# A change to a kernel

A Trainium2 kernel in raw Bass. Each change is traced through the code before it is run; then its result is given, and at the end why.

## The inputs

From the reference program:

~~~python
D_MODEL = 2048
BATCH = 1
SEQ = 512
DEPTH = 1
DEC_BATCH = 8
DEC_SEQ = 1
PAST_LEN = 2048
PAGE_SIZE = 128
N_HEADS = 16
N_KV_HEADS = 2
HEAD_DIM = 64
GROUP = N_HEADS // N_KV_HEADS
ATTN_WIDTH = N_HEADS * HEAD_DIM
KV_WIDTH = N_KV_HEADS * HEAD_DIM
WINDOW = 128
BLOCK = WINDOW
ROPE_THETA = 10000.0
CONV_WIDTH = D_MODEL // 2
CONV_K = 3
D_FF = 5632
PLE_DIM = 256
RMS_EPS = 1e-6
IN_COLS = ATTN_WIDTH + 2 * KV_WIDTH + 3 * CONV_WIDTH + 2 * D_MODEL
kernel_name = "hybrid_swa_sink_shortconv_convffn_step"
_drawn_inputs = setup_inputs
def setup_inputs(seed: int = 0) -> dict:
    key = jax.random.key(seed)
    ks = jax.random.split(key, 26)
    f32 = jnp.float32
    def nrm(k, shape, scale=1.0):
        return jax.random.normal(k, shape, f32) * scale
    def gain(k):
        return 1.0 + 0.05 * jax.random.normal(k, (DEPTH, D_MODEL), f32)
    return {
        "x_prompt": nrm(ks[0], (BATCH, SEQ, D_MODEL)),
        "x_sample": nrm(ks[1], (DEC_BATCH, DEC_SEQ, D_MODEL)),
        "state_attn_k": nrm(ks[2], (DEPTH, DEC_BATCH, WINDOW, N_KV_HEADS, HEAD_DIM)),
        "state_attn_v": nrm(ks[3], (DEPTH, DEC_BATCH, WINDOW, N_KV_HEADS, HEAD_DIM)),
        "state_conv": nrm(ks[4], (DEPTH, DEC_BATCH, CONV_K - 1, CONV_WIDTH)),
        "state_ffn_conv": nrm(ks[5], (DEPTH, DEC_BATCH, CONV_K - 1, D_FF)),
        "p_prompt": nrm(ks[6], (DEPTH, BATCH, SEQ, PLE_DIM)),
        "p_sample": nrm(ks[7], (DEPTH, DEC_BATCH, DEC_SEQ, PLE_DIM)),
        "norm_mix_pre": gain(ks[8]),
        "norm_mix_post": gain(ks[9]),
        "norm_ffn_pre": gain(ks[10]),
        "norm_ffn_post": gain(ks[11]),
        "w_in": nrm(ks[12], (DEPTH, D_MODEL, IN_COLS), D_MODEL ** -0.5),
        "attn_sinks": nrm(ks[13], (DEPTH, N_HEADS), 0.5),
        "conv_w": nrm(ks[14], (DEPTH, CONV_K, CONV_WIDTH), CONV_K ** -0.5),
        "w_attn_branch": nrm(ks[15], (DEPTH, ATTN_WIDTH, D_MODEL), ATTN_WIDTH ** -0.5),
        "w_conv_branch": nrm(ks[16], (DEPTH, CONV_WIDTH, D_MODEL), CONV_WIDTH ** -0.5),
        "b_gate": nrm(ks[17], (DEPTH, 2, D_MODEL), 0.02),
        "w_o": nrm(ks[18], (DEPTH, D_MODEL, D_MODEL), D_MODEL ** -0.5),
        "w_ffn_up": nrm(ks[19], (DEPTH, D_MODEL, 2 * D_FF), D_MODEL ** -0.5),
        "ffn_conv_w": nrm(ks[20], (DEPTH, CONV_K, D_FF), CONV_K ** -0.5),
        "ffn_conv_b": nrm(ks[21], (DEPTH, D_FF), 0.02),
        "w_ffn_down": nrm(ks[22], (DEPTH, D_FF, D_MODEL), D_FF ** -0.5),
        "w_ple": nrm(ks[23], (DEPTH, PLE_DIM, D_MODEL), PLE_DIM ** -0.5),
        "w_ple_gate": nrm(ks[24], (DEPTH, D_MODEL, D_MODEL), D_MODEL ** -0.5),
    }
def setup_inputs(seed=0):
    import zlib
    import numpy as np
    out = dict(_drawn_inputs(seed))
    spreads = {}
    factors = {'attn_sinks': 8.0, 'b_gate': 8.0, 'ffn_conv_b': 5.062}
    for name, (base, spread) in spreads.items():
        noise = np.random.default_rng([zlib.crc32(name.encode()), seed]).standard_normal(out[name].shape)
        drawn = base * np.exp(spread * noise) if base else spread * noise
        out[name] = __import__('jax').numpy.asarray(drawn.astype(out[name].dtype))
    for name, factor in factors.items():
        out[name] = (out[name] * factor).astype(out[name].dtype)
    return out
~~~

## The kernel

This version passes the check below. Parts that the changes do not touch are left out, as marked.

~~~python
from contextlib import ExitStack
import concourse.bass as bass
from concourse import mybir
import numpy as np
P = 128
D = 2048
KD = D // P
TP, TS = 512, 8
T = TP + TS
HALF = T // 2
HD, NH, NKV, GRP = 64, 16, 2, 8
KA = NH * HD // P
FF = 5632
KF = FF // P
CH = 4
# ... lines 16 to 18 left out
BLK = 128
NB = TP // BLK
EPS = 1e-6
SCALE = HD ** -0.5
Q_KV = 0
Q_Q = 2
Q_CONV = Q_Q + KA
# ... lines 26 to 32 left out
M_Q = 2
M_CONV = M_Q + KA
# ... lines 35 to 40 left out
C_CONVW = 4 * KD
C_BGATE = C_CONVW + 3 * KA
C_FCONVW = C_BGATE + 2 * KD
C_FCONVB = C_FCONVW + 3 * KF
NCHAN = C_FCONVB + KF
def build(nc, wstream, x_in, p_in, chan_in, sinkp_in, sinks_in, cstate_in, fstate_in, kcache_in,
# ... lines 47 to 50 left out
    ds = bass.ds
    with ExitStack() as ctx:
# ... lines 53 to 60 left out
        XB = T * 4
# ... lines 62 to 67 left out
        h_hi = at("h_hi", [P, KD, T], r_hhi, f32r)
        h_lo = at("h_lo", [P, KD, T], r_hlo, f32r)
        x_sb = at("x_sb", [P, KD, T], r1)
        a_hi = at("a_hi", [P, KA, T], r1, f32r)
        a_lo = at("a_lo", [P, KA, T], r1 + KA * XB, f32r)
        q_sb = at("q_sb", [P, KA, T], r1 + KA * XB)
        b_hi = at("b_hi", [P, KA, T], r2, f32r)
        b_lo = at("b_lo", [P, KA, T], r2 + KA * XB, f32r)
# ... lines 76 to 83 left out
        rope_in = [sub(f"rope_in{i}", [P, T]) for i in range(2)]
# ... lines 85 to 87 left out
        k_cache = sub("k_cache", [P, TS, BLK])
        v_cache = sub("v_cache", [P, TS, P])
        assert o[0] <= r2 + KD * XB
        o[0] = r3
        SR = 3 * 32 + GRP
        ss_sb = sub("ss_sb", [SR, TS // 2, BLK])
        pTs_sb = sub("pTs_sb", [P, TS // 2, SR])
# ... lines 95 to 100 left out
        s_sb = sub("s_sb", [P, 8, 2 * BLK])
        pT_sb = sub("pT_sb", [P, 4, 4 * BLK])
        q_blk = sub("q_blk", [P, KA, BLK])
        k_blk = sub("k_blk", [P, 2 * BLK])
        v_blk = sub("v_blk", [P, 2, P])
        mask_blk = sub("mask_blk", [P, 2 * BLK])
        c_sb = sub("c_sb", [P, T])
        zb = sub("zb", [P, T + 2])
        cv = sub("cv", [P, T])
        bt = sub("bt", [P, T])
# ... lines 111 to 124 left out
        chan = sub("chan", [P, NCHAN])
        ident = sub("ident", [P, P])
        rotm = sub("rotm", [P, P])
        ones = sub("ones", [P, P])
        rstd = sub("rstd", [P, T])
        sinkp = sub("sinkp", [P, NH])
        sinks = sub("sinks", [P, 1])
        cs_s = sub("cs_s", [P, KA, TS])
        fs_s = sub("fs_s", [P, KF, TS])
        ctail = sub("ctail", [P, KA, TS + 2])
        ftail = sub("ftail", [P, KF, TS + 2])
        small = sub("small", [P, 6, 8])
# ... lines 137 to 140 left out
        rstd2 = sub("rstd2", [P, T])
# ... lines 142 to 163 left out
        pair = [ctx.enter_context(nc.psum_tensor(f"pair{i}", [P, 2, 512], f32)) for i in range(4)]
        bank = [pair[2][:, 0, :], pair[2][:, 1, :], pair[3][:, 0, :], pair[3][:, 1, :]]
# ... lines 166 to 175 left out
        acc_free = sem("acc_free")
# ... lines 177 to 182 left out
        mask_ready = sem("mask_ready")
# ... lines 184 to 195 left out
        pool_set = sem("pool_set")
        rope_rot = sem("rope_rot")
        rope_sin = sem("rope_sin")
        rope_cos = sem("rope_cos")
        rope_done = sem("rope_done")
        v_turned = sem("v_turned")
        v_stored = sem("v_stored")
        v_placed = sem("v_placed")
        k_placed = sem("k_placed")
        ss_ready = sem("ss_ready")
# ... lines 206 to 208 left out
        ss_prob = sem("ss_prob")
        ss_turned = sem("ss_turned")
        ss_copied = sem("ss_copied")
        ss_out = sem("ss_out")
        ss_hi = sem("ss_hi")
        staged_qk = sem("staged_qk")
        staged_v = sem("staged_v")
        s_ready = sem("s_ready")
        m_ready = sem("m_ready")
        e_ready = sem("e_ready")
        prob_ready = sem("prob_ready")
        pT_ready = sem("pT_ready")
        pT_act = sem("pT_act")
        pT_dve = sem("pT_dve")
        pv_ready = sem("pv_ready")
        a_hi_ready = sem("a_hi_ready")
        a_ready = sem("a_ready")
        b_hi_ready = sem("b_hi_ready")
        b_ready = sem("b_ready")
# ... lines 228 to 248 left out
        def wait_alone(eng, semaphore, value):
            eng.wait_ge(semaphore, value)
            eng.sem_inc(passed, 1)
        block = ctx.enter_context(nc.Block())
        @block.sync
        def _(sp):
            sp.dma_start(chan[:, :], chan_in).then_inc(chan_ready, 16)
# ... lines 256 to 270 left out
            with sp.Fori(1, NQ) as q:
                for g in range(4):
                    sp.wait_ge(lo_ready, 4 * q + (g - 3))
                    sp.dma_start(w_raw[:, g, :],
                                 wstream[ds(q, 1), g, :, :].rearrange("a p n -> (a p) n"))\
                      .then_inc(raw_ready[g], 16)
            sp.wait_ge(copy_done, 64)
        @block.tensor
        def _(pe):
            def products(acc, slot, kk, rhi, rlo, k, start, stop):
                w = slice(kk * P, kk * P + P)
                for wt, r, first, last in ((w_hi, rhi, True, False), (w_hi, rlo, False, False),
                                           (w_lo, rhi, False, True)):
                    for h in range(2):
                        mm = pe.matmul(pair[acc][:, h, 0:HALF], wt[:, slot, w],
# ... lines 286 to 292 stand in the diff
                    pe.wait_ge(lo_ready, 4 * q + (g + 1))
                    for kk in range(4):
                        if wait_rows:
                            if rows == 0 and isinstance(q, int):
                                pe.wait_ge(rhs_ready, 4 * g + kk + 1)
                            elif kk == 0:
                                pe.wait_ge(rhs_ready, rows + 4 * g + 4)
# ... lines 300 to 305 stand in the diff
                    mm = pe.matmul(pair[2][:, h, 0:HALF], ones[:, :],
                                   sqacc[:, h * HALF:(h + 1) * HALF], start=True, stop=True)
                mm.then_inc(sum_ready, 1)
            def rotate(r, src):
                pe.wait_ge(acc_free, rope_tile(r))
                if not (isinstance(r, int) and r == 0):
                    pe.wait_ge(rope_sin, r)
                for h in range(2):
                    mm = pe.matmul(pair[3][:, h, 0:HALF], rotm[:, :],
                                   src[:, h * HALF:(h + 1) * HALF], start=True, stop=True)
                mm.then_inc(rope_rot, 1)
            d_tile(0, 0, 0, 0)
            pe.wait_ge(pool_set, 3)
            feature_sum(0, sqacc1)
            d_tile(1, 1, 1, 0, wait_rows=False)
            pe.wait_ge(tab_ready, 16 * 10)
            rotate(0, rope_in[0])
            pe.wait_ge(acc_free, 2)
            pe.wait_ge(inv_ready, 1)
            for b in range(NB):
                pe.transpose(bank[0][:, b * P:(b + 1) * P], vT_sb[:, b * P:(b + 1) * P], ident[:, :])
            pe.transpose(bank[1][0:TS, 0:P], vT_sb[:, TP:T], ident[:, :]).then_inc(v_turned, 1)
            def q_pair(i, first):
                for u in range(2):
                    t = 2 * i + u
                    d_tile(Q_Q + t, M_Q + t, u, 0, wait_rows=False)
                    if not (first and u == 0):
                        rotate(t, rope_in[u])
# ... lines 334 to 399 stand in the diff
                d_tile(q, m, 0, 0, wait_rows=False)
                d_tile(q + 1, m + 1, 1, 0, wait_rows=False)
                for half, (rhi, rlo, ready, n) in enumerate(
                        ((a_hi, a_lo, a_ready, 2 * NB + 1), (b_hi, b_lo, b_ready, KA))):
                    pe.wait_ge(acc_free, m + (1 + half))
                    pe.wait_ge(ready, n)
                    for g in range(2):
                        pe.wait_ge(lo_ready, 4 * q + (9 + 2 * half + g))
                        for kk in range(4):
                            mm = products(half, 2 * half + g, kk, rhi, rlo, 4 * g + kk,
                                          g == 0 and kk == 0, g == 1 and kk == 3)
                        mm.then_inc(w_used, 1)
            with pe.Fori(0, KD // 2) as i:
                for u in range(2):
                    d_tile(Q_O + 2 * i + u, M_O + 2 * i + u, u, KD)
# ... lines 415 to 420 left out
            def up_first():
                pe.wait_ge(acc_free, M_FFN - 1)
                for k in range(KD):
# ... lines 424 to 426 left out
                    mm = products(0, k // 4, k % 4, h_hi, h_lo, k, k == 0, k == KD - 1)
                    if k % 4 == 3:
                        mm.then_inc(w_used, 1)
                    pe.wait_ge(xsq_ready, k + 1)
                    for h in range(2):
                        mm = pe.matmul(pair[2][:, h, 0:HALF], ones[:, :],
                                       sq_b[k % 2][:, h * HALF:(h + 1) * HALF],
                                       start=(k == 0), stop=(k == KD - 1))
                    mm.then_inc(xsq_summed, 1)
            def down(c):
                with pe.Fori(0, KD // 4) as j:
                    for g in range(4):
                        pe.wait_ge(acc_free, M_FFN + M_CHUNK * c + 4 * j + (2 * CH + g - 1))
                        pe.wait_ge(lo_ready, 4 * (Q_FFN + Q_CHUNK * c + j) + (8 * CH + g + 1))
                        for kk in range(CH):
                            if g == 0:
                                pe.wait_ge(f_ready, CH * c + (kk + 1))
                            mm = products(g % 2, g, kk, f_hi, f_lo, kk, kk == 0, kk == CH - 1)
                        mm.then_inc(w_used, 1)
# ... lines 446 to 454 left out
            pe.wait_ge(acc_free, M_GATE)
            pe.wait_ge(p_split, KP)
            for mt in range(KD):
                acc = (0, 1, 3)[mt % 3]
# ... lines 459 to 464 left out
                for kk in range(KP):
                    mm = products(acc, (mt // 2) % 4, 2 * (mt % 2) + kk, p_hi, p_lo, kk,
                                  kk == 0, kk == KP - 1)
                mm.then_inc(w_used if mt % 2 else ple_done, 1)
# ... lines 469 to 473 left out
        def _(act):
            def hi(q, slots=range(4)):
                for g in slots:
                    act.wait_ge(raw_ready[g], 16 * q + 16)
                    if not (isinstance(q, int) and q == 0):
                        act.wait_ge(w_used, 4 * q + (g - 3))
                    nc.scalar.activation(w_hi[:, g, :], w_raw[:, g, :], ACT.Copy)\
                      .then_inc(hi_ready, 1)
            def root(n):
                act.wait_ge(inv_ready, n + 1)
                src = (nv_a, nv_b, nv_b, nv_c)[n]
                nc.scalar.activation(rstd[:, :], src[:, :], ACT.Sqrt).then_inc(rstd_ready, 1)
            def scale_square_x(k, u):
                nc.scalar.activation(h_hi[:, ds(k, 1), :].rearrange("p a t -> p (a t)"),
                                     x_sb[:, ds(k, 1), :].rearrange("p a t -> p (a t)"), ACT.Copy,
                                     scale=chan[:, ds(C_MIXPRE + k, 1)]).then_inc(rhs_hi, 1)
                if not (isinstance(k, int) and k < 2):
                    wait_alone(act, sq_added, k)
                nc.scalar.activation(sq_a[u][:, :], x_sb[:, ds(k, 1), :].rearrange("p a t -> p (a t)"),
                                     ACT.Square).then_inc(sq_ready, 1)
            hi(0, [0])
            act.wait_ge(chan_ready, 16)
            for part, (k0, k1) in enumerate(X_PARTS):
                if part > 2:
                    hi(0, [k0 // 4])
                act.wait_ge(in_ready[part], 16)
                if k1 - k0 < 4:
                    for k in range(k0, k1):
                        scale_square_x(k, k % 2)
                else:
                    with act.Fori(0, 2) as i:
                        for u in range(2):
                            scale_square_x(k0 + 2 * i + u, u)
            hi(1)
            root(0)
# ... lines 509 to 514 stand in the diff
                nc.scalar.activation(ss_sb[r:r + GRP, :, :],
                                     bank[2][r:r + GRP, :].rearrange("p (n s) -> p n s", n=TS // 2),
                                     ACT.Copy, scale=SCALE).then_inc(ss_scaled, 1)
            act.wait_ge(ss_shift, 2)
# ... lines 519 to 551 stand in the diff
                q = Q_MERGE + 3 * i
                hi(q + 1)
                for j, gate in enumerate((ga_sb, gb_sb)):
                    wait_alone(act, acc_free, M_MERGE + 4 * i + (j + 1))
                    nc.scalar.activation(gate[:, :], gate[:, :], ACT.Sigmoid,
                                         bias=chan[:, ds(C_BGATE + KD * j + i, 1)])\
                      .then_inc(gate_out, 1)
                    if j == 0:
                        hi(q + 2)
                then(q)
            warm(ACT.Sigmoid)
            with act.Fori(0, KD - 1) as i:
                gates(i, lambda q: hi(q + 3))
            def split_merged(q):
                for g in range(4):
                    hi(q + 3, [g])
                    for k in range(4 * g, 4 * g + 4):
                        act.wait_ge(merged_ready, k + 1)
                        nc.scalar.activation(h_hi[:, k, :], merged[:, k, :], ACT.Copy)\
# ... lines 571 to 573 left out
            with act.Fori(0, KD // 2) as i:
                for u in range(2):
                    m = 2 * i + u
                    hi(Q_O + 1 + m)
                    act.wait_ge(acc_free, M_O + m + 1)
# ... lines 579 to 582 left out
            def square_new_x(i, first):
                for u in range(2):
                    k = 2 * i + u
                    wait_alone(act, x_new, k + 1)
                    nc.scalar.activation(h_hi[:, ds(k, 1), :].rearrange("p a t -> p (a t)"),
                                         x_sb[:, ds(k, 1), :].rearrange("p a t -> p (a t)"), ACT.Copy,
                                         scale=chan[:, ds(C_FFNPRE + k, 1)]).then_inc(rhs_hi, 1)
# ... lines 590 to 596 left out
            def up(c, t, first=False):
# ... lines 598 to 602 left out
                nc.scalar.activation(ge[:, :], fcv[:, :], ACT.Gelu_apprx_tanh,
                                     bias=chan[:, ds(C_FCONVB + CH * c + t, 1)])\
                  .then_inc(gelu_ready, 1)
                hi(q + 2, range(3))
                wait_alone(act, acc_free, M_FFN + M_CHUNK * c + 2 * t + 2)
                nc.scalar.activation(f_hi[:, ds(t, 1), :].rearrange("p a t -> p (a t)"),
                                     ft[:, :], ACT.Copy).then_inc(f_hi_ready, 1)
                hi(q + 2, [3])
            def down(c, last=False):
                with act.Fori(0, KD // 4) as j:
                    for g in range(4):
                        hi(Q_FFN + Q_CHUNK * c + j + (2 * CH + 1), [g])
                        if last:
                            wait_alone(act, acc_free, M_GATE - KD + 1 + 4 * j + g)
# ... lines 617 to 624 left out
            for k in range(KP):
                nc.scalar.activation(p_hi[:, k, :], p_raw[:, k, :], ACT.Copy).then_inc(p_split_hi, 1)
# ... lines 627 to 679 left out
        def _(dve):
            class Steps:
                base, k = 0, 0
                def at(self, base):
                    self.base, self.k = base, 0
                def done(self, ins):
                    ins.then_inc(dve_step, 1)
                    self.k += 1
                def wait(self):
                    dve.wait_ge(dve_step, self.base + self.k)
            st = Steps()
            def lo(q, slots=range(4)):
                for g in slots:
                    dve.wait_ge(hi_ready, 4 * q + (g + 1))
                    dve.tensor_tensor(w_lo[:, g, :], w_raw[:, g, :], w_hi[:, g, :].bitcast(f32),
                                      ALU.subtract).then_inc(lo_ready, 1)
            def complete(q):
                dve.wait_ge(w_used, 4 * q + 4)
            def scaled(dst, acc, by=rstd):
                return dve.tensor_tensor(two(dst), both(acc), two(by[:, :]), ALU.mult)
            def invert(n):
# ... lines 701 to 708 left out
                st.wait()
                dve.reciprocal(dst[:, :], dst[:, :]).then_inc(inv_ready, 1)
            def row(t_, k):
                return t_[:, ds(k, 1), :].rearrange("p a t -> p (a t)")
            def h_low(k, gain, count):
                dve.wait_ge(rhs_hi, count)
                dve.scalar_tensor_tensor(out=row(h_lo, k), in0=row(x_sb, k),
                                         scalar=chan[:, ds(gain + k, 1)],
                                         in1=row(h_hi, k).bitcast(f32),
                                         op0=ALU.mult, op1=ALU.subtract).then_inc(rhs_ready, 1)
# ... lines 719 to 731 left out
            for nb, wcol, state, dst in ((KA, C_CONVW, cst_sb, cs_s), (KF, C_FCONVW, fst_sb, fs_s)):
                st.wait()
# ... lines 734 to 738 left out
                st.wait()
# ... lines 740 to 745 left out
            scaled(rope_in[0][:, :], 0).then_inc(acc_free, 1)
            st.done(dve.tensor_tensor(rstd2[:, :], rstd[:, :], rstd[:, :], ALU.mult))
            def sine(r):
                dve.wait_ge(rope_rot, r + 1)
                if not (isinstance(r, int) and r == 0):
                    dve.wait_ge(rope_done, r)
                dve.tensor_tensor(two(rope_s[:, :]), both(3), two(sin[:, :]), ALU.mult)\
                   .then_inc(rope_sin, 1)
            lo(2)
            complete(1)
            scaled(vT_sb[:, :], 1).then_inc(acc_free, 1)
            sine(0)
            dve.wait_ge(v_turned, 1)
            st.done(dve.tensor_copy(v_tok[:, 1:NB + 1, :], bank[0].rearrange("p (b s) -> p b s", b=NB)))
            dve.tensor_copy(v_new[:, :], bank[1][0:TS, 0:P]).then_inc(v_stored, 1)
            def q_pair(i, first):
                for u in range(2):
                    t = 2 * i + u
                    lo(Q_Q + 1 + t)
                    complete(Q_Q + t)
                    dve.wait_ge(rope_done, t if not first else max(t, 1))
                    scaled(rope_in[(u + 1) % 2][:, :], u).then_inc(acc_free, 1)
                    if not (first and u == 0):
                        sine(t)
            q_pair(0, True)
            with dve.Fori(1, KA // 2) as i:
                q_pair(i, False)
# ... lines 773 to 778 stand in the diff
                st.done(dve.tensor_scalar(ss_sb[r:r + GRP, :, :],
                                          bank[0][r:r + GRP, :].rearrange("p (n s) -> p n s", n=TS // 2),
                                          SCALE, None, ALU.mult))
            st.wait()
            dve.wait_ge(ss_scaled, 2)
            sm = small[0:SR, :, 0:TS // 2]
            st.done(dve.tensor_reduce(sm[:, 0, :], ss_sb[:, :, :], AX.X, ALU.max))
            st.wait()
            st.done(dve.tensor_scalar(sm[:, 0, :], sm[:, 0, :], sinks[0:SR, :], None, ALU.max))
            st.wait()
            dve.tensor_scalar(sm[:, 1, :], sm[:, 0, :], -1.0, sinks[0:SR, :], ALU.mult, ALU.add)\
               .then_inc(ss_shift, 1)
            def per_row(col):
# ... lines 792 to 797 stand in the diff
            st.done(dve.tensor_tensor(sm[:, 3, :], sm[:, 3, :], sm[:, 2, :], ALU.add))
            st.wait()
            st.done(dve.reciprocal(sm[:, 4, :], sm[:, 3, :]))
# ... lines 801 to 806 stand in the diff
               .then_inc(ss_copied, 1)
            dve.wait_ge(ss_hi, 1)
# ... lines 809 to 889 stand in the diff
                dve.wait_ge(rhs_hi, KD + k + 1)
                dve.tensor_tensor(h_lo[:, k, :], merged[:, k, :], h_hi[:, k, :].bitcast(f32),
                                  ALU.subtract).then_inc(rhs_ready, 1)
            def gates(i, last=False):
                q = Q_MERGE + 3 * i
                for j, gate in enumerate((ga_sb, gb_sb)):
                    lo(q + (1 + j))
                    complete(q + j)
                    scaled(gate[:, :], j).then_inc(acc_free, 1)
                for j, (gate, part) in enumerate(((ga_sb, ma_sb), (gb_sb, mb_sb))):
                    for g in range(2 * j, 2 * j + 2):
                        lo(q + 3, [g])
                        if last:
                            for k in range(4 * g, 4 * g + 4 if g < 3 else 4 * g):
                                m_low(k)
                    dve.wait_ge(gate_out, 2 * i + (j + 1))
                    dve.wait_ge(w_used, 4 * q + (10 + 2 * j))
                    scaled(part[:, :], j, gate).then_inc(acc_free, 1)
                dve.wait_ge(acc_free, M_MERGE + 4 * i + 4)
# ... lines 909 to 915 left out
            with dve.Fori(0, KD // 2) as i:
                for u in range(2):
# ... lines 918 to 920 left out
                    dve.tensor_copy(two(row(y_sb, m)), both(u)).then_inc(acc_free, 1)
# ... lines 922 to 952 left out
            PERT = 5
            def up(c, t, start, first=False):
# ... lines 955 to 957 left out
                if first:
# ... lines 959 to 961 left out
                    dve.wait_ge(pool_set, 6)
                st.at(start + PERT * tile)
                complete(q)
                scaled(fzb[:, 2:T + 2], 0).then_inc(acc_free, 1)
                lo(q + 1, [3])
                dve.wait_ge(acc_free, M_FFN + M_CHUNK * c + 2 * t + 1)
# ... lines 968 to 1015 left out
            base = start + PERT * KF
# ... lines 1017 to 1049 left out
        def _(pool):
            def row(t_, k):
                return t_[:, ds(k, 1), :].rearrange("p a t -> p (a t)")
# ... lines 1053 to 1142 left out
def kernel(**inputs):
# ... lines 1144 to 1175 left out
    chan = np.concatenate([cols(v["norm_mix_pre"]), cols(v["norm_mix_post"]),
# ... lines 1177 to 1179 left out
    sk = v["attn_sinks"][0].reshape(NKV, 2, 4)
    sinkp = np.broadcast_to(sk.transpose(1, 0, 2).reshape(1, NH), (P, NH))
# ... lines 1182 to 1239 left out
~~~

## The check

Each version is built for the chip and then run in the instruction-level simulator with its race detector on. The run must end, and the outputs must be finite and agree with the reference within bounds. A version can fail by a data race, a semaphore race, a deadlock, NaN or inf, wrong values, a read of memory that it has not written, or a refusal by the build. The simulator fills memory that was never written with NaN and refuses most reads of bytes that still belong to an earlier tile. The race detector takes semaphore waits and drains, with what follows from them, as order. Queue order serves between TensorE's matmuls and transposes, except in the row-tile case below; on another engine it does not order a compute instruction's write after an earlier compute instruction's read, whatever the distance. It also counts as data races, when nothing orders them, two engines on one PSUM bank and 32-partition quadrant, reads included; two matmuls from different row tiles of one tiling mode into one bank and quadrant; and two Pool instructions in which different Q7 cores both read or both write the same 16 partitions, the cores being counted from each operand's start partition. A wait on an engine's compute instruction covers its earlier compute instructions. Most reads of SBUF or PSUM bytes last written under another tensor's name are refused, padding included.

## Change 1, to the kernel above

~~~diff
--- before.py
+++ after.py
@@ -286,7 +286,7 @@
                                        r[:, k, h * HALF:(h + 1) * HALF],
                                        start=start and first, stop=stop and last)
                 return mm
-            def d_tile(q, m, acc, rows, wait_rows=True, rhi=h_hi, rlo=h_lo):
+            def d_tile(q, m, acc, rows, wait_rows=True, rhi=h_hi, rlo=h_lo, between={}):
                 if not (isinstance(m, int) and m < 2):
                     pe.wait_ge(acc_free, m - 1)
                 for g in range(4):
@@ -300,6 +300,8 @@
                         mm = products(acc, g, kk, rhi, rlo, 4 * g + kk,
                                       g == 0 and kk == 0, g == 3 and kk == 3)
                     mm.then_inc(w_used, 1)
+                    if g in between:
+                        between[g]()
             def feature_sum(n, sqacc):
                 pe.wait_ge(sq_added, 16 * n + 17)
                 for h in range(2):
@@ -334,66 +336,85 @@
             q_pair(0, True)
             with pe.Fori(1, KA // 2) as i:
                 q_pair(i, False)
-            rotate(KA, rope_in[KA % 2])
-            pe.wait_ge(rope_done, KA + 1)
-            pe.wait_ge(k_placed, 1)
-            pe.wait_ge(v_stored, 1)
-            pe.wait_ge(rope_sin, KA + 1)
-            for g in range(NKV):
-                for n in range(TS):
-                    r = 32 * (2 * g + n % 2)
-                    mm = pe.matmul(bank[2 * g][r:r + GRP, (n // 2) * P:(n // 2 + 1) * P],
-                                   q_sb[HD * g:HD * g + HD, :, TP + n],
-                                   k_cache[HD * g:HD * g + HD, n, :], start=True, stop=True)
-                mm.then_inc(ss_ready, 1)
-            pe.wait_ge(ss_prob, 1)
-            for n in range(TS // 2):
-                mm = pe.transpose(bank[1][:, n * SR:(n + 1) * SR], ss_sb[:, n, :],
-                                  ident[0:SR, 0:SR])
-            mm.then_inc(ss_turned, 1)
-            pe.wait_ge(ss_copied, 1)
-            pe.wait_ge(v_placed, 16)
-            for g in range(NKV):
-                for n in range(TS):
-                    r = 32 * (2 * g + n % 2)
-                    mm = pe.matmul(bank[0][HD * g:HD * g + HD, n * TS:(n + 1) * TS],
-                                   v_cache[:, n, HD * g:HD * g + HD], pTs_sb[:, n // 2, r:r + GRP],
-                                   start=True, stop=True)
-            mm.then_inc(ss_out, 1)
-            with pe.Fori(0, NB) as i:
-                for u in range(2):
-                    q = Q_CONV + 6 * i + 3 * u
-                    m = M_CONV + 6 * i + 3 * u
-                    pe.wait_ge(staged_qk, 2 * i + 2)
-                    for j in (1, 2, 3, 0):
-                        if j == 0:
-                            pe.wait_ge(a_ready, 2 * i + (u + 1))
-                        g, th = j // 2, j % 2
-                        for v in range(2):
-                            mm = pe.matmul(bank[j][:, v * 256:(v + 1) * 256],
-                                           q_blk[HD * g:HD * g + HD, 4 * u + 2 * th + v, :],
-                                           k_blk[HD * g:HD * g + HD, :], start=True, stop=True)
-                        mm.then_inc(s_ready, 1)
-                    d_tile(q, m, (3 * u) % 2, 0, wait_rows=False)
-                    d_tile(q + 1, m + 1, (3 * u + 1) % 2, 0, wait_rows=False)
-                    pe.wait_ge(prob_ready, 2 * i + (u + 1))
-                    for g in range(NKV):
-                        for j in range(2):
-                            for t in range(4):
-                                mm = pe.transpose(bank[2 * g + j][:, t * P:(t + 1) * P],
-                                                  s_sb[:, 4 * g + t, j * P:(j + 1) * P],
-                                                  ident[:, :])
-                            mm.then_inc(pT_ready, 1)
-                    d_tile(q + 2, m + 2, (3 * u + 2) % 2, 0, wait_rows=False)
-                    pe.wait_ge(staged_v, i + 1)
-                    pe.wait_ge(pT_act, 4 * i + (2 * u + 2))
-                    pe.wait_ge(pT_dve, 4 * i + (2 * u + 2))
-                    for g in range(NKV):
-                        for j in range(2):
-                            mm = pe.matmul(bank[0][HD * g:HD * g + HD, :],
-                                           v_blk[:, j, HD * g:HD * g + HD],
-                                           pT_sb[:, 2 * g + j, :], start=(j == 0), stop=(j == 1))
-                    mm.then_inc(pv_ready, 1)
+            def sample_scores():
+                pe.wait_ge(rope_done, KA + 1)
+                pe.wait_ge(k_placed, 1)
+                pe.wait_ge(v_stored, 1)
+                pe.wait_ge(rope_sin, KA + 1)
+                for g in range(NKV):
+                    for n in range(TS):
+                        r = 32 * (2 * g + n % 2)
+                        mm = pe.matmul(bank[2 * g][r:r + GRP, (n // 2) * P:(n // 2 + 1) * P],
+                                       q_sb[HD * g:HD * g + HD, :, TP + n],
+                                       k_cache[HD * g:HD * g + HD, n, :], start=True, stop=True)
+                    mm.then_inc(ss_ready, 1)
+            def sample_turn():
+                pe.wait_ge(ss_prob, 1)
+                for n in range(TS // 2):
+                    mm = pe.transpose(bank[1][:, n * SR:(n + 1) * SR], ss_sb[:, n, :],
+                                      ident[0:SR, 0:SR])
+                mm.then_inc(ss_turned, 1)
+            def sample_values():
+                pe.wait_ge(ss_copied, 1)
+                pe.wait_ge(v_placed, 16)
+                for g in range(NKV):
+                    for n in range(TS):
+                        r = 32 * (2 * g + n % 2)
+                        mm = pe.matmul(bank[0][HD * g:HD * g + HD, n * TS:(n + 1) * TS],
+                                       v_cache[:, n, HD * g:HD * g + HD], pTs_sb[:, n // 2, r:r + GRP],
+                                       start=True, stop=True)
+                mm.then_inc(ss_out, 1)
+            def scores(i, u):
+                pe.wait_ge(staged_qk, 2 * i + 2)
+                for j in (1, 2, 3, 0):
+                    if j == 0:
+                        pe.wait_ge(a_ready, 2 * i + (u + 1))
+                    g, th = j // 2, j % 2
+                    for v in range(2):
+                        mm = pe.matmul(bank[j][:, v * 256:(v + 1) * 256],
+                                       q_blk[HD * g:HD * g + HD, 4 * u + 2 * th + v, :],
+                                       k_blk[HD * g:HD * g + HD, :], start=True, stop=True)
+                    mm.then_inc(s_ready, 1)
+            def turn(i, u):
+                pe.wait_ge(prob_ready, 2 * i + (u + 1))
+                for g in range(NKV):
+                    for j in range(2):
+                        for t in range(4):
+                            mm = pe.transpose(bank[2 * g + j][:, t * P:(t + 1) * P],
+                                              s_sb[:, 4 * g + t, j * P:(j + 1) * P],
+                                              ident[:, :])
+                        mm.then_inc(pT_ready, 1)
+            def values(i, u):
+                pe.wait_ge(staged_v, i + 1)
+                pe.wait_ge(pT_act, 4 * i + (2 * u + 2))
+                pe.wait_ge(pT_dve, 4 * i + (2 * u + 2))
+                for g in range(NKV):
+                    for j in range(2):
+                        mm = pe.matmul(bank[0][HD * g:HD * g + HD, :],
+                                       v_blk[:, j, HD * g:HD * g + HD],
+                                       pT_sb[:, 2 * g + j, :], start=(j == 0), stop=(j == 1))
+                mm.then_inc(pv_ready, 1)
+            d_tile(Q_CONV, M_CONV, 0, 0, wait_rows=False,
+                   between={0: lambda: rotate(KA, rope_in[KA % 2]), 2: sample_scores})
+            d_tile(Q_CONV + 1, M_CONV + 1, 1, 0, wait_rows=False,
+                   between={1: sample_turn, 2: sample_values})
+            scores(0, 0)
+            d_tile(Q_CONV + 2, M_CONV + 2, 0, 0, wait_rows=False)
+            turn(0, 0)
+            values(0, 0)
+            def half_block(i, u):
+                q = Q_CONV + 6 * i + 3 * u
+                m = M_CONV + 6 * i + 3 * u
+                scores(i, u)
+                d_tile(q, m, (3 * u) % 2, 0, wait_rows=False)
+                d_tile(q + 1, m + 1, (3 * u + 1) % 2, 0, wait_rows=False)
+                turn(i, u)
+                d_tile(q + 2, m + 2, (3 * u + 2) % 2, 0, wait_rows=False)
+                values(i, u)
+            half_block(0, 1)
+            with pe.Fori(1, NB) as i:
+                half_block(i, 0)
+                half_block(i, 1)
             with pe.Fori(0, KD) as i:
                 q = Q_MERGE + 3 * i
                 m = M_MERGE + 4 * i
@@ -509,6 +530,7 @@
             hi(2)
             with act.Fori(0, KA) as t:
                 hi(Q_Q + 1 + t)
+            hi(Q_CONV + 1)
             act.wait_ge(ss_ready, 2)
             act.wait_ge(pool_set, 5)
             for r in (64, 96):
@@ -519,33 +541,50 @@
             nc.scalar.activation(ss_sb[:, :, :], ss_sb[:, :, :], ACT.Exp).then_inc(ss_exp, 1)
             nc.scalar.activation(small[0:SR, 2, 0:4], small[0:SR, 1, 0:4], ACT.Exp)\
               .then_inc(ss_exp, 1)
+            hi(Q_CONV + 2)
             act.wait_ge(ss_out, 1)
             nc.scalar.activation(a_hi[:, :, TP:T],
                                  bank[0][:, 0:TS * GRP].rearrange("p (n t) -> p t n", n=TS),
                                  ACT.Copy).then_inc(ss_hi, 1)
-            with act.Fori(0, NB) as i:
-                for u in range(2):
-                    q = Q_CONV + 6 * i + 3 * u
-                    hi(q + 1)
-                    act.wait_ge(m_ready, 2 * i + (u + 1))
-                    for h in range(8):
-                        nc.scalar.activation(s_sb[:, h, :], s_sb[:, h, :], ACT.Exp,
-                                             bias=small[:, 1, h:h + 1],
-                                             accum_out=small[:, 3, h:h + 1])
-                    nc.scalar.activation(small[:, 4, 0:8], small[:, 2, 0:8], ACT.Exp)\
-                      .then_inc(e_ready, 1)
-                    hi(q + 2)
-                    for j in range(2):
-                        act.wait_ge(pT_ready, 8 * i + (4 * u + j + 1))
-                        nc.scalar.activation(pT_sb[:, j, :], bank[j], ACT.Copy).then_inc(pT_act, 1)
-                    hi(q + 3)
-                    wait_alone(act, acc_free, M_CONV + 6 * i + (3 * u + 3))
-                    nc.scalar.activation(b_hi[:, ds(2 * i + u, 1), :].rearrange("p a t -> p (a t)"),
-                                         bt[:, :], ACT.Copy).then_inc(b_hi_ready, 1)
-                    wait_alone(act, pv_ready, 2 * i + (u + 1))
-                    nc.scalar.activation(a_hi[:, 4 * u:4 * u + 4, ds(i * BLK, BLK)],
-                                         bank[0].rearrange("p (t s) -> p t s", t=4),
-                                         ACT.Copy).then_inc(a_hi_ready, 1)
+            def exponentials(i, u):
+                act.wait_ge(m_ready, 2 * i + (u + 1))
+                for h in range(8):
+                    nc.scalar.activation(s_sb[:, h, :], s_sb[:, h, :], ACT.Exp,
+                                         bias=small[:, 1, h:h + 1],
+                                         accum_out=small[:, 3, h:h + 1])
+                nc.scalar.activation(small[:, 4, 0:8], small[:, 2, 0:8], ACT.Exp)\
+                  .then_inc(e_ready, 1)
+            def turned(i, u):
+                for j in range(2):
+                    act.wait_ge(pT_ready, 8 * i + (4 * u + j + 1))
+                    nc.scalar.activation(pT_sb[:, j, :], bank[j], ACT.Copy).then_inc(pT_act, 1)
+            def conv_out(i, u):
+                wait_alone(act, acc_free, M_CONV + 6 * i + (3 * u + 3))
+                nc.scalar.activation(b_hi[:, ds(2 * i + u, 1), :].rearrange("p a t -> p (a t)"),
+                                     bt[:, :], ACT.Copy).then_inc(b_hi_ready, 1)
+            def attention_out(i, u):
+                wait_alone(act, pv_ready, 2 * i + (u + 1))
+                nc.scalar.activation(a_hi[:, 4 * u:4 * u + 4, ds(i * BLK, BLK)],
+                                     bank[0].rearrange("p (t s) -> p t s", t=4),
+                                     ACT.Copy).then_inc(a_hi_ready, 1)
+            def half_block(i, u):
+                q = Q_CONV + 6 * i + 3 * u
+                hi(q + 1)
+                exponentials(i, u)
+                hi(q + 2)
+                turned(i, u)
+                hi(q + 3)
+                conv_out(i, u)
+                attention_out(i, u)
+            hi(Q_CONV + 3)
+            exponentials(0, 0)
+            conv_out(0, 0)
+            turned(0, 0)
+            attention_out(0, 0)
+            half_block(0, 1)
+            with act.Fori(1, NB) as i:
+                half_block(i, 0)
+                half_block(i, 1)
             def warm(func):
                 nc.scalar.activation(table_out[:, :], chan[:, 0:1], func)
             def gates(i, then):
@@ -773,6 +812,7 @@
             sine(KA)
             dve.wait_ge(rope_done, 1)
             dve.tensor_copy(k_cache[:, :, 0], kT_sb[:, BLK + TP:BLK + T]).then_inc(k_placed, 1)
+            lo(Q_CONV + 1)
             dve.wait_ge(ss_ready, 1)
             dve.wait_ge(pool_set, 5)
             for r in (0, 32):
@@ -792,6 +832,86 @@
                 return sm[:, col, :].unsqueeze(2).to_broadcast([SR, TS // 2, BLK])
             dve.tensor_tensor(ss_sb[:, :, :], ss_sb[:, :, :], per_row(0), ALU.subtract)\
                .then_inc(ss_shift, 1)
+            def masked_scores(i, u):
+                if u == 0:
+                    dve.wait_ge(mask_ready, 16 * i + 16)
+                for n, j in enumerate((1, 2, 3, 0)):
+                    g, th = j // 2, j % 2
+                    wait_alone(dve, s_ready, 8 * i + (4 * u + n + 1))
+                    for v in range(2):
+                        h = 4 * g + 2 * th + v
+                        ins = dve.tensor_tensor_reduce(
+                            s_sb[:, h, :], bank[j][:, v * 256:(v + 1) * 256], mask_blk[:, :],
+                            SCALE, -3.0e38, ALU.add, ALU.max, small[:, 0, h:h + 1])
+                st.done(ins)
+                st.wait()
+                sk = sinkp[:, 8 * u:8 * u + 8]
+                st.done(dve.tensor_tensor(small[:, 0, 0:8], small[:, 0, 0:8], sk, ALU.max))
+                st.wait()
+                st.done(dve.tensor_scalar(small[:, 1, 0:8], small[:, 0, 0:8], -1.0, None, ALU.mult))
+                dve.tensor_tensor(small[:, 2, 0:8], sk, small[:, 0, 0:8], ALU.subtract)\
+                   .then_inc(m_ready, 1)
+            def c_out(i, u):
+                q = Q_CONV + 6 * i + 3 * u
+                complete(q)
+                scaled(c_sb[:, :], (3 * u) % 2, rstd2).then_inc(acc_free, 1)
+            def probabilities(i, u):
+                j2 = 2 * i + u
+                dve.wait_ge(e_ready, j2 + 1)
+                st.done(dve.tensor_tensor(small[:, 3, 0:8], small[:, 3, 0:8], small[:, 4, 0:8],
+                                          ALU.add))
+                st.wait()
+                st.done(dve.reciprocal(small[:, 5, 0:8], small[:, 3, 0:8]))
+                st.wait()
+                dve.tensor_tensor(s_sb[:, :, :], s_sb[:, :, :],
+                                  small[:, 5, 0:8].unsqueeze(2).to_broadcast([P, 8, 2 * BLK]),
+                                  ALU.mult).then_inc(prob_ready, 1)
+            def z_conv(i, u):
+                q = Q_CONV + 6 * i + 3 * u
+                m = M_CONV + 6 * i + 3 * u
+                j2 = 2 * i + u
+                complete(q + 1)
+                dve.wait_ge(acc_free, m + 1)
+                scaled(zb[:, 2:T + 2], (3 * u + 1) % 2, c_sb).then_inc(acc_free, 1)
+                dve.wait_ge(acc_free, m + 2)
+                st.done(dve.tensor_scalar(cv[:, 0:TP], zb[:, 0:TP],
+                                          chan[:, ds(C_CONVW + j2, 1)], None, ALU.mult))
+                st.wait()
+                st.done(dve.scalar_tensor_tensor(out=cv[:, 0:TP], in0=zb[:, 1:TP + 1],
+                                                 scalar=chan[:, ds(C_CONVW + KA + j2, 1)],
+                                                 in1=cv[:, 0:TP], op0=ALU.mult, op1=ALU.add))
+                st.wait()
+                st.done(dve.scalar_tensor_tensor(out=cv[:, 0:TP], in0=zb[:, 2:TP + 2],
+                                                 scalar=chan[:, ds(C_CONVW + 2 * KA + j2, 1)],
+                                                 in1=cv[:, 0:TP], op0=ALU.mult, op1=ALU.add))
+                st.done(dve.scalar_tensor_tensor(out=cv[:, TP:T], in0=zb[:, TP + 2:T + 2],
+                                                 scalar=chan[:, ds(C_CONVW + 2 * KA + j2, 1)],
+                                                 in1=row(cs_s, j2), op0=ALU.mult, op1=ALU.add))
+                dve.tensor_copy(row(ctail, j2), zb[:, TP:T + 2])
+                st.wait()
+                st.done(dve.tensor_tensor(cv[:, :], cv[:, :], rstd[:, :], ALU.mult))
+            def turned(i, u):
+                for j in range(2):
+                    dve.wait_ge(pT_ready, 8 * i + (4 * u + j + 3))
+                    dve.tensor_copy(pT_sb[:, 2 + j, :], bank[2 + j]).then_inc(pT_dve, 1)
+            def b_conv(i, u):
+                q = Q_CONV + 6 * i + 3 * u
+                complete(q + 2)
+                st.wait()
+                scaled(bt[:, :], (3 * u + 2) % 2, cv).then_inc(acc_free, 1)
+            def conv_low(i, u):
+                j2 = 2 * i + u
+                dve.wait_ge(b_hi_ready, j2 + 1)
+                dve.tensor_tensor(row(b_lo, j2), bt[:, :], row(b_hi, j2).bitcast(f32),
+                                  ALU.subtract).then_inc(b_ready, 1)
+            def attention_low(i, u):
+                j2 = 2 * i + u
+                dve.wait_ge(a_hi_ready, j2 + 1)
+                dve.tensor_tensor(a_lo[:, 4 * u:4 * u + 4, ds(i * BLK, BLK)],
+                                  bank[0].rearrange("p (t s) -> p t s", t=4),
+                                  a_hi[:, 4 * u:4 * u + 4, ds(i * BLK, BLK)].bitcast(f32),
+                                  ALU.subtract).then_inc(a_ready, 1)
+            c_out(0, 0)
             dve.wait_ge(ss_exp, 2)
             st.done(dve.tensor_reduce(sm[:, 3, :], ss_sb[:, :, :], AX.X, ALU.add))
             st.wait()
@@ -801,6 +921,7 @@
             st.wait()
             dve.tensor_tensor(ss_sb[:, :, :], ss_sb[:, :, :], per_row(4), ALU.mult)\
                .then_inc(ss_prob, 1)
+            lo(Q_CONV + 2)
             dve.wait_ge(ss_turned, 1)
             dve.tensor_copy(pTs_sb[:, :, :],
                             bank[1][:, 0:TS // 2 * SR].rearrange("p (a b) -> p a b", a=TS // 2))\
@@ -809,81 +930,34 @@
             dve.tensor_tensor(a_lo[:, :, TP:T],
                               bank[0][:, 0:TS * GRP].rearrange("p (n t) -> p t n", n=TS),
                               a_hi[:, :, TP:T].bitcast(f32), ALU.subtract).then_inc(a_ready, 1)
-            base = st.base + st.k
             PER = 2 * 10
-            dve.wait_ge(pool_set, 5)
-            with dve.Fori(0, NB) as i:
+            z_conv(0, 0)
+            masked_scores(0, 0)
+            lo(Q_CONV + 3)
+            probabilities(0, 0)
+            b_conv(0, 0)
+            turned(0, 0)
+            conv_low(0, 0)
+            attention_low(0, 0)
+            def half_block(i, u):
+                q = Q_CONV + 6 * i + 3 * u
+                masked_scores(i, u)
+                lo(q + 1)
+                c_out(i, u)
+                probabilities(i, u)
+                lo(q + 2)
+                z_conv(i, u)
+                turned(i, u)
+                lo(q + 3)
+                b_conv(i, u)
+                conv_low(i, u)
+                attention_low(i, u)
+            half_block(0, 1)
+            base = st.base + st.k - PER
+            with dve.Fori(1, NB) as i:
                 st.at(base + PER * i)
-                for u in range(2):
-                    q = Q_CONV + 6 * i + 3 * u
-                    m = M_CONV + 6 * i + 3 * u
-                    j2 = 2 * i + u
-                    if u == 0:
-                        dve.wait_ge(mask_ready, 16 * i + 16)
-                    for n, j in enumerate((1, 2, 3, 0)):
-                        g, th = j // 2, j % 2
-                        wait_alone(dve, s_ready, 8 * i + (4 * u + n + 1))
-                        for v in range(2):
-                            h = 4 * g + 2 * th + v
-                            ins = dve.tensor_tensor_reduce(
-                                s_sb[:, h, :], bank[j][:, v * 256:(v + 1) * 256], mask_blk[:, :],
-                                SCALE, -3.0e38, ALU.add, ALU.max, small[:, 0, h:h + 1])
-                    st.done(ins)
-                    st.wait()
-                    sk = sinkp[:, 8 * u:8 * u + 8]
-                    st.done(dve.tensor_tensor(small[:, 0, 0:8], small[:, 0, 0:8], sk, ALU.max))
-                    st.wait()
-                    st.done(dve.tensor_scalar(small[:, 1, 0:8], small[:, 0, 0:8], -1.0, None, ALU.mult))
-                    dve.tensor_tensor(small[:, 2, 0:8], sk, small[:, 0, 0:8], ALU.subtract)\
-                       .then_inc(m_ready, 1)
-                    lo(q + 1)
-                    complete(q)
-                    scaled(c_sb[:, :], (3 * u) % 2, rstd2).then_inc(acc_free, 1)
-                    dve.wait_ge(e_ready, j2 + 1)
-                    st.done(dve.tensor_tensor(small[:, 3, 0:8], small[:, 3, 0:8], small[:, 4, 0:8],
-                                              ALU.add))
-                    st.wait()
-                    st.done(dve.reciprocal(small[:, 5, 0:8], small[:, 3, 0:8]))
-                    st.wait()
-                    dve.tensor_tensor(s_sb[:, :, :], s_sb[:, :, :],
-                                      small[:, 5, 0:8].unsqueeze(2).to_broadcast([P, 8, 2 * BLK]),
-                                      ALU.mult).then_inc(prob_ready, 1)
-                    lo(q + 2)
-                    complete(q + 1)
-                    dve.wait_ge(acc_free, m + 1)
-                    scaled(zb[:, 2:T + 2], (3 * u + 1) % 2, c_sb).then_inc(acc_free, 1)
-                    dve.wait_ge(acc_free, m + 2)
-                    st.done(dve.tensor_scalar(cv[:, 0:TP], zb[:, 0:TP],
-                                              chan[:, ds(C_CONVW + j2, 1)], None, ALU.mult))
-                    st.wait()
-                    st.done(dve.scalar_tensor_tensor(out=cv[:, 0:TP], in0=zb[:, 1:TP + 1],
-                                                     scalar=chan[:, ds(C_CONVW + KA + j2, 1)],
-                                                     in1=cv[:, 0:TP], op0=ALU.mult, op1=ALU.add))
-                    st.wait()
-                    st.done(dve.scalar_tensor_tensor(out=cv[:, 0:TP], in0=zb[:, 2:TP + 2],
-                                                     scalar=chan[:, ds(C_CONVW + 2 * KA + j2, 1)],
-                                                     in1=cv[:, 0:TP], op0=ALU.mult, op1=ALU.add))
-                    st.done(dve.scalar_tensor_tensor(out=cv[:, TP:T], in0=zb[:, TP + 2:T + 2],
-                                                     scalar=chan[:, ds(C_CONVW + 2 * KA + j2, 1)],
-                                                     in1=row(cs_s, j2), op0=ALU.mult, op1=ALU.add))
-                    dve.tensor_copy(row(ctail, j2), zb[:, TP:T + 2])
-                    st.wait()
-                    st.done(dve.tensor_tensor(cv[:, :], cv[:, :], rstd[:, :], ALU.mult))
-                    for j in range(2):
-                        dve.wait_ge(pT_ready, 8 * i + (4 * u + j + 3))
-                        dve.tensor_copy(pT_sb[:, 2 + j, :], bank[2 + j]).then_inc(pT_dve, 1)
-                    lo(q + 3)
-                    complete(q + 2)
-                    st.wait()
-                    scaled(bt[:, :], (3 * u + 2) % 2, cv).then_inc(acc_free, 1)
-                    dve.wait_ge(b_hi_ready, j2 + 1)
-                    dve.tensor_tensor(row(b_lo, j2), bt[:, :], row(b_hi, j2).bitcast(f32),
-                                      ALU.subtract).then_inc(b_ready, 1)
-                    dve.wait_ge(a_hi_ready, j2 + 1)
-                    dve.tensor_tensor(a_lo[:, 4 * u:4 * u + 4, ds(i * BLK, BLK)],
-                                      bank[0].rearrange("p (t s) -> p t s", t=4),
-                                      a_hi[:, 4 * u:4 * u + 4, ds(i * BLK, BLK)].bitcast(f32),
-                                      ALU.subtract).then_inc(a_ready, 1)
+                half_block(i, 0)
+                half_block(i, 1)
                 assert st.k == PER, st.k
             base += NB * PER
             def m_low(k):
~~~

### Trace

1. The hunks, in order.
 - `d_tile` gains `between={}` and calls `between[g]()` after group g's `mm.then_inc(w_used, 1)`.
 - PE: the sample attention moves from before the conv tiles into them. `rotate(KA, ...)` runs after group 0 of tile Q_CONV and `sample_scores` after group 2. `sample_turn` runs after group 1 of tile Q_CONV+1 and `sample_values` after group 2. Banks 0, 1, 2 and pair[3] are touched, with `ss_ready`, `ss_prob`, `ss_turned`, `ss_copied`, `ss_out`. Half block (0,0) is peeled and the loop starts at 1.
 - ACT: `hi(Q_CONV + 1)` goes before the wait on `ss_ready`, `hi(Q_CONV + 2)` after the sample exponentials, `hi(Q_CONV + 3)` after `ss_hi`. The block body is split into functions, with a peeled (0,0) order.
 - DVE: `lo(Q_CONV + 1)` goes before `ss_ready`, `c_out(0, 0)` before `ss_exp`, `lo(Q_CONV + 2)` between `ss_prob` and `ss_turned`. Next come a peeled half block and a new `base`. The second `dve.wait_ge(pool_set, 5)` is removed.

2. Constants. KA = 1024/128 = 8, so Q_CONV = 2 + 8 = 10 and M_CONV = 10. Each dense tile adds 4 to `w_used`. `complete(q)` waits for 4q+4, so tile 10 takes `w_used` from 40 to 44 and tile 11 from 44 to 48. `hi(q)` for slot g waits for `w_used` 4q+g-3, which is the use of slot g by tile q-1. `lo(q)` for slot g waits for `hi_ready` 4q+g+1.

3. Tile 10 on PE. Weights: the last `lo(Q_Q + 1 + t)` with t=7 is `lo(10)`, so `lo_ready` reaches 44 without the new code. The accumulator wait is `acc_free` >= 9, covering tile 8, the previous user of pair[0]. After group 0, `rotate(8, rope_in[0])` runs. The last q tile has u=1 and writes `rope_in[(1+1)%2]`, which is `rope_in[0]`, so the operand is the right one. Its `pe.wait_ge(rope_sin, r)` closes the previous read of pair[3]. The definition of `rope_tile` is left out, and its call is otherwise as before.

4. Can `sample_scores` wait for something queued behind the new `lo(11)`? It waits for `rope_done` 9, `k_placed` 1, `v_stored` 1 and `rope_sin` 9. DVE issues `sine(KA)` and the `k_placed` copy before `lo(Q_CONV + 1)`, and `v_stored` far earlier. `rope_done` comes from lines left out. On the printed engines nothing here needs `lo(11)`. Bank 0's previous reader is the `v_tok` copy, and the later `v_stored` instruction on the same engine covers it. Bank 2 is half of pair[3], and the wait on `rope_sin` 9 covers the sine read. Group 3 then follows, and `w_used` reaches 44.

5. ACT `hi(11)`: slots 0..3 need `w_used` 41, 42, 43, 44. Slot 3 needs PE's group 3 of tile 10, which is issued after `sample_scores`. By step 4 the scores do not depend on `hi(11)`, so this closes. SP's reload of q=11 waits for `lo_ready` 41+g, which `lo(10)` supplies. DVE's `lo(11)` then raises `lo_ready` to 48.

6. Tile 11 on PE, m=11, acc=1. `acc_free` >= 10 is met by the ten tiles 0..9. Groups 0 and 1 run and `w_used` is 46. `sample_turn` then waits for `ss_prob` 1. Does its producer depend on later groups? DVE scales rows 0 and 32, waits for `ss_scaled` 2 (ACT, after `hi(11)`), reduces and increments `ss_shift`. ACT's `Exp` instructions increment `ss_exp` before `hi(Q_CONV + 2)`. `c_out(0, 0)` needs `complete(10)`, which is `w_used` 44 and already met. Then `ss_prob` follows. None of this asks for `w_used` above 46, so the turn proceeds and writes bank 1, whose last reader (`v_new`) is covered by `v_stored`.

7. PE goes on: group 2 of tile 11 needs `lo_ready` 47, available from `lo(11)`. Its increment brings `w_used` to 47. Then `between[2]` is `sample_values`, whose first line is `pe.wait_ge(ss_copied, 1)`. Group 3 of tile 11, the only source of `w_used` 48, stands behind that wait on PE's queue.

8. Who gives `ss_copied`? On DVE, in order:
 - `.then_inc(ss_prob, 1)`
 - `lo(Q_CONV + 2)`
 - `dve.wait_ge(ss_turned, 1)`
 - the copy into `pTs_sb` with `.then_inc(ss_copied, 1)`

 So `lo(12)` must be complete in all four slots before the copy is issued. Its waits are `hi_ready` 49, 50, 51, 52.

9. Who gives `hi_ready` 52? ACT's `hi(Q_CONV + 2)`, with `w_used` waits of 45, 46, 47 and 48 for slots 0..3. Slots 0 and 1 pass during tile 11's first groups. Slot 2 passes at 47, since the increment precedes `between[2]()`. Slot 3 needs 48.

10. Could the 48 come from elsewhere? `w_used` is incremented by matmuls, all on PE's in-order queue, where the next increment is group 3 of tile 11. `hi_ready` is incremented in `hi`, and ACT itself is stopped inside `hi(12)` at slot 3. The guard `isinstance(q, int) and q == 0` skips the wait only for q=0, and here q=12. The default `slots=range(4)` applies on both engines, so slot 3 is not left for later. The cycle is therefore closed:
 - PE waits for `ss_copied` 1 at `w_used` = 47.
 - DVE, before that copy, waits for `hi_ready` 52.
 - ACT, before that increment, waits for `w_used` 48.

11. Does the TensorE reorder window open it? The Trainium skill's page on TensorE says only LDWEIGHTS is pulled ahead, and matmuls keep program order. Group 3's increment sits on a matmul behind an unmet semaphore wait, so it cannot fire. Timing does not matter: the three waits are unconditional and outside any loop.

12. An earlier fault? The early `c_out(0, 0)` writes `c_sb` while `ss_sb` is live. Lines 95 to 100, which fix the address of `s_sb` and what follows against `ss_sb`, are left out, so nothing is settled about an overlap. `rstd2` was written by a `st.done` long before, and later `st.wait()` calls cover it. The dropped second wait on `pool_set` 5 is covered by the first, higher up on the same engine.

13. The rest, briefly. The peeled PE order scores, tile 12, turn, values agrees with ACT's exponentials, `conv_out`, `turned`. DVE's `base = st.base + st.k - PER` gives the right base at i=1 after one full block of 20 steps, if each block counts 20. None of that is reached.

14. Weighing. The three-engine cycle of steps 7 to 10 is certain on every schedule and is met in tile 11, before any conv block completes. The possible overlap in step 12 rests on unseen lines. The forecast is that the run stops with PE, ACT and DVE waiting on each other.

Verdict before the run: it deadlocks (chance of passing: 3 in 100).

### Result

The version deadlocked.

~~~text
DeadlockException: Deadlock detected!
simulate(): machine quiescent with 10 timeline(s) still parked — deadlock:
  Core 0: PE waits for DVE, DVE waits for ACT, ACT waits for PE.
  The program has branches, so an instruction said to be still to come may never run.
  Core 0: PE is stuck at I-1091 (EventSemaphore, just before kernel.py:363): ss_copied (Sem146) is 0 and must be >= 1. DVE I-6441 (TensorCopy, kernel.py:926) would add 1, but comes 1 instruction after I-6439, where DVE is stuck.
  Core 0: DVE is stuck at I-6439 (TensorTensor, kernel.py:733): hi_ready (Sem104) is 51 and must be >= 52. ACT I-4776 (Activation, kernel.py:501) would add 1, but ACT is stuck at it; 144 more instructions would add to it.
  Core 0: ACT is stuck at I-4776 (Activation, kernel.py:501): w_used (Sem106) is 47 and must be >= 48. PE I-1132 (Matmult, kernel.py:285) would add 1, but comes 40 instructions after I-1091, where PE is stuck; 108 more instructions would add to it.
  Core 0: PL is stuck at I-8097 (RegisterAlu, just before kernel.py:1162): s_ready (Sem151) is 0 and must be >= 8. PE I-1135 (Matmult, kernel.py:374) would add 1, but comes 42 instructions after I-1091, where PE
~~~

## Trying a fix

Steps 7 to 10 found this cycle. PE's ss_copied (0 of 1), DVE's hi_ready (51 of 52) and ACT's w_used (47 of 48) are its three waits. `lo(Q_CONV + 2)` must follow the `ss_copied` copy, which frees PE's group 3 without undoing the interleaving.

~~~diff
--- before.py
+++ after.py
@@ -922,9 +922,9 @@
             dve.tensor_tensor(ss_sb[:, :, :], ss_sb[:, :, :], per_row(4), ALU.mult)\
                .then_inc(ss_prob, 1)
-            lo(Q_CONV + 2)
             dve.wait_ge(ss_turned, 1)
             dve.tensor_copy(pTs_sb[:, :, :],
                             bank[1][:, 0:TS // 2 * SR].rearrange("p (a b) -> p a b", a=TS // 2))\
                .then_inc(ss_copied, 1)
+            lo(Q_CONV + 2)
             dve.wait_ge(ss_hi, 1)
             dve.tensor_tensor(a_lo[:, :, TP:T],
~~~

The copy now needs only `ss_turned`, so `sample_values` and group 3 of tile 11 run, `w_used` reaches 48, and `hi(12)`, `lo(12)` and `ss_hi` follow. No semaphore total changes, and the peeled half block still counts 10 steps. The remaining risk is a second fault hidden so far: the early `c_out` and `z_conv` write buffers whose earlier tenants, and Pool's part, are on left-out lines. That leaves a pass likely, not certain. Chance of passing: 82 in 100.

The patched version passed the check.

The pass confirms that moving `lo(Q_CONV + 2)` behind the `ss_copied` copy cures the cycle in the check; the patched version was not run on a chip. It gives up preparing slots 0 and 1 of tile 12 while DVE awaits `ss_turned`. Slot 2 needs `w_used` 47, which PE gives only after `sample_turn` but before its wait for `ss_copied`. So `range(3)` could stay ahead without closing this cycle, with `[3]` behind: with `sample_values` kept ahead of group 3 on PE, the "must" of the try holds for slot 3 alone. The forecast's risk in left-out lines was a guess, and no fault showed there.

## Why change 1 failed

The rule comes from the code: a wait must not stand ahead, on its queue, of what its own producer needs. In the starting kernel the whole sample attention stood before the first conv tile on PE, and on DVE no `lo` of a later tile stood between `ss_prob` and `ss_copied`. A chip would hang too: the three waits are unconditional, and the debugging page of the Trainium skill lists unsatisfiable semaphore waits as a cause.

The trace in hindsight. The forecast was right, and steps 7 to 10 decided it. Step 13 attaches a needless condition: `base` is right at i=1 "if each block counts 20". At i=1, `base + PER` is `st.base + st.k` whatever the count; 20 matters from i=2, and `assert st.k == PER` tests it. Step 12 left open an overlap of `c_sb` with the live `ss_sb`, resting on left-out lines. The patched version keeps `c_out(0, 0)` in that place, so its pass settles the doubt for the checker. Step 4 relied on left-out lines for `rope_done`; the run got past `sample_scores`, which settles it.

To carry over. When work with its own handshakes is inserted between the weight groups of a matmul tile, list for each slot the `w_used`, `hi_ready` and `lo_ready` values that the other engines need before they issue the awaited increment. None may come from a group queued after the insertion.
